# A change to a kernel

A Trainium2 kernel in Tile. Each change is traced through the code before it is run; then its result is given, and at the end why.

## The inputs

From the reference program:

~~~python
D_MODEL = 1024
BATCH = 1
SEQ = 1024
DEPTH = 1
CHUNK = 128
GM_GROUPS = 8
GM_WIDTH = 512
GM_GROUP_DIM = GM_WIDTH // GM_GROUPS
N_HEADS = 8
N_KV_HEADS = 2
HEAD_DIM = 64
Q_PER_KV = N_HEADS // N_KV_HEADS
Q_WIDTH = N_HEADS * HEAD_DIM
KV_WIDTH = N_KV_HEADS * HEAD_DIM
WINDOW = 128
BLOCK = 128
N_BRANCH = 2
D_FF = ((-(-8 * D_MODEL // 3) + 255) // 256) * 256
IN_WIDTH = 2 * GM_WIDTH + Q_WIDTH + 2 * KV_WIDTH + N_BRANCH * D_MODEL
N_MOD = 6
EPS = 1e-6
NEG_INF = -1e30
kernel_name = "hybrid_gmlp_swa_alibi_adaln_encoder"
_drawn_inputs = setup_inputs
def setup_inputs(seed: int = 0) -> dict:
    key = jax.random.key(seed)
    ks = jax.random.split(key, 20)
    f32 = jnp.float32
    def nrm(k, shape, scale):
        return jax.random.normal(k, shape, f32) * scale
    def gain(k, shape):
        return 1.0 + 0.02 * jax.random.normal(k, shape, f32)
    L, D = DEPTH, D_MODEL
    return {
        "x": nrm(ks[0], (BATCH, SEQ, D), 1.0),
        "c": nrm(ks[1], (BATCH, D), 1.0),
        "w_ada": nrm(ks[2], (L, D, N_MOD * D), 0.5 * D ** -0.5),
        "b_ada": nrm(ks[3], (L, N_MOD * D), 0.02),
        "norm1_g": gain(ks[4], (L, D)),
        "w_in": nrm(ks[5], (L, D, IN_WIDTH), D ** -0.5),
        "gm_v_g": gain(ks[6], (L, GM_WIDTH)),
        "gm_w_s": nrm(ks[7], (L, GM_GROUPS, CHUNK, CHUNK), CHUNK ** -0.5),
        "gm_b_s": gain(ks[8], (L, GM_GROUPS, CHUNK)),
        "q_norm_g": gain(ks[9], (L, HEAD_DIM)),
        "k_norm_g": gain(ks[10], (L, HEAD_DIM)),
        "attn_sink": nrm(ks[11], (L, N_HEADS), 0.5),
        "w_a": nrm(ks[12], (L, GM_WIDTH, D), GM_WIDTH ** -0.5),
        "w_b": nrm(ks[13], (L, Q_WIDTH, D), Q_WIDTH ** -0.5),
        "w_o": nrm(ks[14], (L, D, D), D ** -0.5),
        "norm2_g": gain(ks[15], (L, D)),
        "w_ffn_in": nrm(ks[16], (L, D, 2 * D_FF), D ** -0.5),
        "w_ffn_out": nrm(ks[17], (L, D_FF, D), D_FF ** -0.5),
    }
def setup_inputs(seed=0):
    import zlib
    import numpy as np
    out = dict(_drawn_inputs(seed))
    spreads = {}
    factors = {'b_ada': 2.792,
     'norm1_g': 8.0,
     'gm_v_g': 8.0,
     'gm_b_s': 8.0,
     'q_norm_g': 8.0,
     'k_norm_g': 8.0,
     'attn_sink': 8.0,
     'norm2_g': 8.0}
    for name, (base, spread) in spreads.items():
        noise = np.random.default_rng([zlib.crc32(name.encode()), seed]).standard_normal(out[name].shape)
        drawn = base * np.exp(spread * noise) if base else spread * noise
        out[name] = __import__('jax').numpy.asarray(drawn.astype(out[name].dtype))
    for name, factor in factors.items():
        out[name] = (out[name] * factor).astype(out[name].dtype)
    return out
~~~

## The kernel

This version passes the check below. Parts that the changes do not touch are left out, as marked.

~~~python
from contextlib import ExitStack
import concourse.bass as bass
import concourse.tile as tile
from concourse import mybir
from concourse.masks import make_identity
from concourse._compat import with_exitstack
F32 = mybir.dt.float32
F32R = mybir.dt.float32r
BF16 = mybir.dt.bfloat16
AF = mybir.ActivationFunctionType
ALU = mybir.AluOpType
AX = mybir.AxisListType
PSUM = bass.MemoryType.PSUM
P = 128
D = 1024
S = 1024
KT = D // P
HALF = 512
NT = HALF // P
# ... lines 20 to 23 left out
NH = 8
NKV = 2
QPK = NH // NKV
DFF = 2816
NF = DFF // P
EPS = 1e-6
NEG = -1e30
UNIT = 1024
FA, FB, FC = 2, 1, 4
@with_exitstack
def kernel_body(
    ctx: ExitStack,
# ... lines 36 to 51 left out
    w_gate: bass.AP,
    w_up: bass.AP,
    w_out: bass.AP,
    outT: bass.AP,
):
# ... lines 57 to 59 left out
        def __init__(self, eng):
            self.eng = eng
        def __getattr__(self, name):
            f = getattr(self.eng, name)
            def call(*args, **kw):
                ins = f(*args, **kw)
                if in_order[0]:
                    tc.keep_in_program_order(ins)
                return ins
            return call
    V, A, G, T = (Engine(e) for e in (nc.vector, nc.scalar, nc.gpsimd, nc.tensor))
    pool = lambda name, bufs=1, **kw: tc.tile_pool(name=name, bufs=bufs, **kw)
    const = ctx.enter_context(pool("const"))
    wpool = ctx.enter_context(pool("wpool", 3))
    hpool = ctx.enter_context(pool("hpool", 4))
    mid = ctx.enter_context(pool("mid", 8))
# ... lines 76 to 89 stand in the diff
    def stream(tag):
        return t2.tile([P, 512], F32, tag=tag, name=nm(tag), bufs=2)
    def midt(dt, shape):
        return mid.tile([P, 2048], dt, tag="mid", name=nm("mid")).rearrange(
            "p (a b) -> p a b", a=shape
        )
    def hid():
        return hpool.tile([P, 2048], F32R, tag="h", name=nm("h")).rearrange(
            "p (a b) -> p a b", a=4
        )
    def sm(n, name):
        return small.tile([P, n], F32, tag=name, name=nm(name))
    def load(dst, src):
        tc.keep_in_program_order(nc.sync.dma_start(dst, src))
    def store(dst, src):
        nc.gpsimd.dma_start(dst, src)
    def after(ins, prev):
        if prev is not None:
            tc.add_manual_dep(
                ins.ins, prev.ins.name,
                mybir.DependencyInfo(mybir.DependencyClass.NoSync, mybir.DependencyReason.DATA),
                reason="issue order")
        return ins
    def raw_unit(src):
        r = wpool.tile([P, UNIT], F32, tag="raw", name=nm("raw"))
        load(r, src)
        return r
    def unit(src, eng=None, raw=None):
        r = raw if raw is not None else raw_unit(src)
        h = wpool.tile([P, UNIT], F32R, tag="wh", name=nm("wh"))
        l = wpool.tile([P, UNIT], F32R, tag="wl", name=nm("wl"))
        A.copy(h, r)
        (eng or V).tensor_tensor(l, r, h.bitcast(F32), op=ALU.subtract)
        return h, l
    def mm3(out, a, b, first, last):
        T.matmul(out, a[0], b[0], start=first, stop=False)
        T.matmul(out, a[0], b[1], start=False, stop=False)
        T.matmul(out, a[1], b[0], start=False, stop=last)
# ... lines 128 to 134 left out
    V.tensor_scalar(zeros, ones, 0.0, None, op0=ALU.mult)
# ... lines 136 to 140 left out
    def load_cond():
        crow = wpool.tile([P, UNIT], F32, tag="raw", name="crow")[0:1, :]
# ... lines 143 to 145 left out
    def silu_rows(crow):
        pcs = [at_bank() for _ in range(2)]
        for i, pc in enumerate(pcs):
            T.matmul(pc, ones[0:1, :], crow[:, i * 512 : (i + 1) * 512], start=True, stop=True)
        return pcs
    def silu_cond(pcs):
        for i, pc in enumerate(pcs):
            A.activation(silu_c[:, i * 512 : (i + 1) * 512], pc, AF.Silu)
    mod = const.tile([P, 48], F32, tag="mod", name="mod")
    acc_mod = const.tile([P, 48], F32, tag="acc_mod", name="acc_mod")
    SH1, SC1, GT1, SH2, SC2, GT2 = (8 * i for i in range(6))
    def ada_dot(r, col):
        V.scalar_tensor_tensor(
            out=r, in0=r, scalar=1.0, in1=silu_c, op0=ALU.mult, op1=ALU.mult,
            accum_out=acc_mod[:, col : col + 1],
        )
    def ada_end(col, gain=None):
        o = mod[:, col : col + 1]
        if gain is None:
            V.tensor_scalar(o, acc_mod[:, col : col + 1], bada[:, col : col + 1],
                            0.5 if GT1 <= col < SH2 else 1.0, op0=ALU.add, op1=ALU.mult)
        else:
            V.scalar_tensor_tensor(
                out=o, in0=acc_mod[:, col : col + 1], scalar=badap[:, col : col + 1],
                in1=gain, op0=ALU.add, op1=ALU.mult,
            )
    def ada_pair(k):
        r = midt(F32, 2)
        load(r.rearrange("p a b -> p (a b)"), w_ada1[k])
        return r
    x1d = dram.tile([D, S], F32, tag="x1d", name="x1d")
    NP = NF // 2
    wS = dram.tile([NP, P, 4 * HALF], F32, tag="wS", name="wS")
    tA = dram.tile([NP, P, 4 * HALF], F32, tag="tA", name="tA")
    tB = dram.tile([NP, P, 4 * HALF], F32, tag="tB", name="tB")
    apool_ctx = ExitStack()
    apool = apool_ctx.enter_context(pool("apool"))
    attp = apool_ctx.enter_context(pool("attp", 6))
# ... lines 184 to 189 left out
    bias = apool.tile([P, NH, 384], BF16, tag="bias", name="bias")
    def attention_constants():
        load(rows, rowv.partition_broadcast(P))
        tc.keep_in_program_order(V.scalar_tensor_tensor(
            out=gqk, in0=gq, scalar=HD ** -0.5, in1=gk, op0=ALU.mult, op1=ALU.mult))
# ... lines 195 to 197 left out
        G.iota(d0, pattern=[[1, 384]], base=-P, channel_multiplier=-1,
               allow_small_or_imprecise_dtypes=True)
        V.tensor_scalar(d1, d0, -1.0, None, op0=ALU.mult)
        V.tensor_tensor(d0, d0, d1, op=ALU.max)
        V.tensor_scalar(d1, d0, float(P), NEG, op0=ALU.is_gt, op1=ALU.mult)
# ... lines 203 to 211 left out
        T.matmul(bank, zero, one.unsqueeze(1).to_broadcast([P, 4, P]), start=True, stop=False)
# ... lines 213 to 239 left out
        V.scalar_tensor_tensor(out=dst, in0=src, scalar=mod[:, sc + k : sc + k + 1], in1=rb,
                               op0=ALU.mult, op1=ALU.mult)
        A.activation(hH, dst, AF.Identity, bias=shift)
        V.scalar_tensor_tensor(out=hL, in0=dst, scalar=shift, in1=hH.bitcast(F32),
                               op0=ALU.add, op1=ALU.subtract)
    def split(src, dh, dl, eng=None):
        A.copy(dh, src)
        (eng or V).tensor_tensor(dl, src, dh.bitcast(F32), op=ALU.subtract)
# ... lines 248 to 276 left out
    def k_transpose(i, kds):
        n = len(kds)
        pt = at_bank()
        for h in range(NKV):
            for a, kd in enumerate(kds):
                o = (h * n + a) * P
                T.transpose(pt[:, o : o + P], kd[:, h].rearrange("p a b -> p (a b)"), ident)
        src = pt[:, : NKV * n * P].rearrange("p (h t) -> p h t", h=NKV)
        cols = slice(i * P, (i + n) * P)
        A.copy(kbuf[:, 0, :, cols], src)
        V.tensor_tensor(kbuf[:, 1, :, cols], src, kbuf[:, 0, :, cols].bitcast(F32), op=ALU.subtract)
    def q_norm(q):
        qq = tmp()
        A.activation(qq, q, AF.Square)
        ms = sm(NH, "qms")
        V.tensor_reduce(out=ms, in_=qq.rearrange("p (h d) -> p h d", d=HD), axis=AX.X, op=ALU.add)
        V.tensor_scalar(ms, ms, 1.0 / HD, EPS, op0=ALU.mult, op1=ALU.add)
        r = sm(NH, "qrs")
        G.tensor_tensor(r, ms, nhalf[:, :NH], op=ALU.pow)
        return r
    def q_scale(q, r):
        q3 = q.rearrange("p (h d) -> p h d", d=HD)
        V.tensor_tensor(q3, q3, r.unsqueeze(2).to_broadcast([P, NH, HD]), op=ALU.mult)
        out = []
        for g in range(2):
            qg = q3[:, g * 4 : g * 4 + 4, :]
            qhl = attp.tile([P, 512], F32R, tag="pt", name=nm("qhl"), bufs=6)
            q4 = qhl.rearrange("p (h a d) -> p h a d", a=2, d=HD)
            split(qg, q4[:, :, 0, :], q4[:, :, 1, :])
            out.append(qhl)
        return out
    def q_transpose(qhls, qdst):
        for g, qhl in enumerate(qhls):
            pt = at_bank()
            for j in range(4):
                T.transpose(pt[:, j * P : (j + 1) * P].bitcast(F32R),
                            qhl[:, j * P : (j + 1) * P], identr)
            A.copy(qdst[:, g * 4 : g * 4 + 4, :], pt.rearrange("p (h t) -> p h t", t=P))
# ... lines 315 to 319 left out
    def scores(b, koff, kv, qs):
        lo, nsb, c0 = window(b, koff)
        n = nsb * P
        kc = slice(lo * P, lo * P + n)
        mx = sm(QPK, "mx")
        lbs = []
        for j in range(QPK):
            h = kv * QPK + j
            ps = at_bank()
            T.matmul(ps[:, :n], qs[:, h, :], kbuf[:, 0, kv, kc], start=True, stop=False)
            T.matmul(ps[:, :n], qs[:, h, :], kbuf[:, 1, kv, kc], start=False, stop=True)
            lb = attp.tile([P, 384], F32, tag="lb", name=nm("lb"), bufs=8)[:, :n]
            V.tensor_tensor_reduce(
                out=lb, in0=ps[:, :n], in1=bias[:, h, c0 : c0 + n], op0=ALU.add,
                op1=ALU.max, scale=1.0, scalar=-3.0e38, accum_out=mx[:, j : j + 1],
            )
            lbs.append(lb)
        hs = slice(kv * QPK, (kv + 1) * QPK)
        nmx = sm(QPK, "nmx")
        V.scalar_tensor_tensor(out=nmx, in0=mx, scalar=-1.0, in1=nsink[:, hs],
                               op0=ALU.mult, op1=ALU.min)
        es = sm(QPK, "es")
        V.tensor_tensor(es, sinkb[:, hs], nmx, op=ALU.add)
        return lbs, nmx, es
    def exps(lbs, nmx, es):
        den = sm(QPK, "den")
        for j in range(QPK):
            act[0] = after(A.activation(lbs[j], lbs[j], AF.Exp, bias=nmx[:, j : j + 1],
                                        accum_out=den[:, j : j + 1]), act[0])
        act[0] = after(A.activation(es, es, AF.Exp), act[0])
        return den
    def normalise(lbs, es, den):
        V.tensor_tensor(den, den, es, op=ALU.add)
        V.reciprocal(den, den)
        for j in range(QPK):
            V.tensor_scalar(lbs[j], lbs[j], den[:, j : j + 1], None, op0=ALU.mult)
    def transposed(lbs):
        pts = []
        for c in range(0, lbs[0].shape[-1], P):
            pt = at_bank()
            for j in range(QPK):
                T.transpose(pt[:, j * P : (j + 1) * P], lbs[j][:, c : c + P], ident)
            pH = attp.tile([P, 512], F32R, tag="pt", name=nm("pH"), bufs=6)
            pL = attp.tile([P, 512], F32R, tag="pt", name=nm("pL"), bufs=6)
            split(pt, pH, pL)
            pts.append((pH, pL))
        return pts
    def values(b, koff, kv, pts, vts, i, oH, oL):
        lo = window(b, koff)[0]
        po = at_bank()
        for sb, pt in enumerate(pts):
            vt = vts[lo + sb]
            for e in range(2):
                T.matmul(po, vt[:, kv, :], pt[e], start=sb + e == 0,
                         stop=sb == len(pts) - 1 and e == 1)
        rows = slice(kv * HD, (kv + 1) * HD)
        rest = slice((1 - kv) * HD, (2 - kv) * HD)
        o = stream("xs")[rows, :]
        A.copy(o, po[rest, :])
# ... lines 379 to 384 stand in the diff
    h2m = []
    h_next = []
    early = []
    sums = []
    ada_queue = (
        [(GT1 + i, None) for i in range(8)]
        + [(SC2 + i, g2c[:, i : i + 1]) for i in range(8)]
        + [(SH2 + i, None) for i in range(8)]
        + [(GT2 + i, None) for i in range(8)]
    )
    def ada_next(n):
        for _ in range(n):
            if ada_queue:
                col, gain = ada_queue.pop(0)
                ada_dot(raw_unit(w_ada2[col - GT1]), col)
                ada_end(col, gain)
    def x_rows(hf, k):
        return xT[k * P : (k + 1) * P, hf * HALF : (hf + 1) * HALF]
    def half(hf):
        base = hf * NT
        koff = 0 if hf == 0 else NT - 1
        if hf == 0:
            in_order[0] = True
            xt = [midt(F32, 1) for _ in range(3)]
            xt = [xt[k // 3][:, 0, k % 3 * 640 : (k % 3 + 1) * 640] for k in range(KT)]
            hl4 = midt(F32R, 16)
# ... lines 411 to 416 left out
            wq0, wk0 = raw_unit(w_q[0]), raw_unit(w_kv[0])
            cond = silu_rows(crow)
            ss = ss_tile()
            sqs = [midt(F32, 1)[:, 0, :] for _ in range(3)]
            for k in range(KT):
                sq = sqs[k // 3][:, k % 3 * 640 : (k % 3 + 1) * 640]
                A.activation(sq, xt[k], AF.Square)
# ... lines 424 to 430 left out
            wq = unit(None, G, wq0)
# ... lines 432 to 434 left out
            rb = ss_tile()
            A.copy(rb[:, :HALF], spread(rcol[0], NT))
            V.tensor_copy(rb[:, HALF:], spread(rcol[0][:, NT : NT + 1], 1))
            wk = unit(None, G, wk0)
# ... lines 439 to 442 left out
        nkv = NT + 1 - 2 * hf
        qps = [mm_bank() for _ in range(NT)]
        kbk = [at_bank() for _ in range(3)]
        if hf == 0:
# ... lines 447 to 451 left out
        for k in range(KT):
            if hf == 0:
                x = xt[k]
                h4 = hl4[:, k, :]
                sh = mod[:, SH1 + k : SH1 + k + 1]
                if k < KT - 1:
                    r = ada_pair(k + 1)
                V.scalar_tensor_tensor(out=x, in0=x, scalar=mod[:, SC1 + k : SC1 + k + 1], in1=rb,
                                       op0=ALU.mult, op1=ALU.mult)
                ada_end(SH1 + k)
                A.activation(hH[k // 4][:, k % 4, :], x[:, :HALF], AF.Identity, bias=sh)
                A.activation(h4, x[:, HALF:], AF.Identity, bias=sh)
                A.activation(x[:, HALF:], x[:, HALF:], AF.Identity, bias=sh)
                G.tensor_tensor(hl4[:, KT + k, :], x[:, HALF:], h4.bitcast(F32), op=ALU.subtract)
                if k < KT - 1:
                    ada_dot(r[:, 0, :], SC1 + k + 1)
                V.scalar_tensor_tensor(out=hL[k // 4][:, k % 4, :], in0=x[:, :HALF], scalar=sh,
                                       in1=hH[k // 4][:, k % 4, :].bitcast(F32),
                                       op0=ALU.add, op1=ALU.subtract)
# ... lines 471 to 473 left out
            elif k == 0:
                wq, wk = early.pop(0), early.pop(0)
            if k == 4:
                wk = unit(w_kv[1], V)
            if k % 2 == 1 and k < KT - 1:
                wq_next = unit(w_q[(k + 1) // 2], G)
            sts = [(hH[k // 4][:, k % 4, t * P : (t + 1) * P], hL[k // 4][:, k % 4, t * P : (t + 1) * P])
                   for t in range(NT)]
            ksts = sts + [(hl4[:, k, :], hl4[:, KT + k, :])] if hf == 0 else sts[1:]
            oq, ok = (k % 2) * 512, (k % 4) * 256
            q_parts = [(qps[t], sts[t], wq, oq, 512, True, True) for t in range(NT)]
            k_parts = [(kps[t], ksts[t], wk, ok, 256, hf == 1 or t == 4, hf == 1 or t % 2 or t == 4)
# ... lines 486 to 510 left out
        kraw, banks = [], []
# ... lines 512 to 529 left out
        def prepare(eng=G):
            if srcs:
                units.append(unit(srcs.pop(0), eng))
# ... lines 533 to 580 left out
        kdt = mid.tile([P, 2048], F32, tag="mid", name=nm("kd")).rearrange(
            "p (t h a d) -> p t h a d", h=NKV, a=2, d=HD)
# ... lines 583 to 603 left out
        work = [(i, kv) for i in range(NT) for kv in range(NKV)]
# ... lines 605 to 617 left out
        for t in range(NT):
            (A.copy if t % 2 else V.tensor_copy)(vgs[t], vps[t])
        den = exps(*sc)
        prepare(G)
        pts = None
        for s in range(nw):
# ... lines 624 to 630 left out
            if s == nw - 1:
                for vg in vgs:
                    act[0] = after(A.activation(vg, vg, AF.Gelu_apprx_tanh), act[0])
                for t, vg in enumerate(vgs):
                    V.tensor_tensor_reduce(
                        out=stream("hs"), in0=vg, in1=vg, op0=ALU.mult, op1=ALU.add,
                        scale=1.0, scalar=0.0, accum_out=vr[:, t : t + 1])
                V.tensor_scalar(vr, vr, 1.0 / GW, EPS, op0=ALU.mult, op1=ALU.add)
                G.tensor_tensor(vr, vr, nhalf[:, :NT], op=ALU.pow)
            if s:
                i, kv = work[s - 1]
                values(base + i, koff, kv, pts, vts, i, oH, oL)
            if s == nw - 1:
                for vg in vgs:
                    V.tensor_tensor(vg, vg, vgain, op=ALU.mult)
# ... lines 646 to 648 left out
        for t, vg in enumerate(vgs):
            cs = slice(t * HD, (t + 1) * HD)
            v3 = vg.rearrange("p (g d) -> p g d", d=HD)
            A.activation(vH[:, :, cs], v3, AF.Identity, scale=vr[:, t : t + 1])
            V.scalar_tensor_tensor(
                out=vL[:, :, cs], in0=v3, scalar=vr[:, t : t + 1], in1=vH[:, :, cs].bitcast(F32),
                op0=ALU.mult, op1=ALU.subtract)
            if t == 1:
                i, kv = work[-1]
                values(base + i, koff, kv, pts, vts, i, oH, oL)
                fill(99)
        for t in range(NT):
            act[0] = after(A.activation(ut[:, t, :], ut[:, t, :], AF.Gelu_apprx_tanh), act[0])
        prepare()
        ws = units[8]
        for gp in range(GROUPS // 2):
            pg = at_bank()
            for e in range(2):
                g = 2 * gp + e
                wc = slice(g * P, (g + 1) * P)
                mm3(pg[:, e * 256 : (e + 1) * 256], (ws[0][:, wc], ws[1][:, wc]),
                    (vH[:, g, :], vL[:, g, :]), True, True)
            for e in range(2):
                g = 2 * gp + e
                uu = ut[:, :, g * HD : (g + 1) * HD]
                V.scalar_tensor_tensor(
                    out=uu, in0=pg[:, e * 256 : (e + 1) * 256].rearrange("p (n d) -> p n d", d=HD),
                    scalar=bsT[:, g : g + 1], in1=uu, op0=ALU.add, op1=ALU.mult,
                )
        def gate_act(pg):
            sg = tmp()
            A.activation(sg, pg, AF.Tanh, scale=0.5)
            return sg
        sgs = [gate_act(pg) for pg in gates0]
        prepare()
        for ct in range(4):
            pt = at_bank()
            for t in range(NT):
                T.transpose(pt[:, t * P : (t + 1) * P], ut[:, t, ct * P : (ct + 1) * P], ident)
# ... lines 688 to 690 left out
        for d in range(KT):
            if d % 4 == 0:
                mH[d // 4] = midt(F32R, 4)
                mL[d // 4] = midt(F32R, 4)
            ms = []
            in_order[0] = d < 2
            if d > 1:
                wg2 = unit(w_gb[d])
                wab = unit(w_ab[d], G)
                wg1 = unit(w_ga[d])
# ... lines 701 to 703 left out
            for (wg, o, br) in ((wg2, 512, (oH, oL)), (wg1, 0, (gH, gL))):
                sg = gate_act(gate(wg)) if d > 1 else sgs.pop(0)
                pb = mm_bank()
                for k in range(4):
                    kc = slice(o + k * P, o + (k + 1) * P)
                    mm3(pb, (wab[0][:, kc], wab[1][:, kc]),
                        (br[0][:, k, :], br[1][:, k, :]), k == 0, k == 3)
                V.scalar_tensor_tensor(out=sg, in0=sg, scalar=1.0, in1=pb, op0=ALU.add, op1=ALU.mult)
                ms.append(sg)
            G.tensor_tensor(ms[0], ms[0], ms[1], op=ALU.add)
            split(ms[0], mH[d // 4][:, d % 4, :], mL[d // 4][:, d % 4, :])
            in_order[0] = False
            if d > 1:
                ada_next(2 + hf)
            if hf == 0:
                xk = stream("hs")
                load(xk, x_rows(1, d))
                if d == 0:
                    ssn = ss_tile()[:, :HALF]
# ... lines 723 to 728 stand in the diff
        else:
            h2[0] = dst
            x1B.extend([midt(F32, 4), midt(F32, 4)])
            h2m.extend([midt(F32, 4), midt(F32, 4)])
        ss = ss_tile()[:, :HALF]
        wo_next = unit(w_o[0])
        for d in range(KT):
            wo = wo_next
            if d < KT - 1:
# ... lines 738 to 743 stand in the diff
            load(xr, x_rows(hf, d))
            pw = mm_bank()
            for k in range(KT):
                kc = slice(k * P, (k + 1) * P)
                mm3(pw, (wo[0][:, kc], wo[1][:, kc]),
                    (mH[k // 4][:, k % 4, :], mL[k // 4][:, k % 4, :]), k == 0, k == KT - 1)
            if d == 0:
                rb = spread(rcol[1 + hf], NT)
            hi, lo = (t[d // 4][:, d % 4, :] for t in dst)
            modulate(xk, rb, d, SC1 if hf == 0 else SC2, SH1 if hf == 0 else SH2, hi, lo,
                     xk if hf == 0 else h2m[d // 4][:, d % 4, :])
            x1 = tmp() if hf == 0 else x1B[d // 4][:, d % 4, :]
            V.scalar_tensor_tensor(out=x1, in0=pw, scalar=mod[:, GT1 + d : GT1 + d + 1], in1=xr,
                                   op0=ALU.mult, op1=ALU.add)
            sumsq(x1, d == 0, ss)
            store(x1d[d * P : (d + 1) * P, hf * HALF : (hf + 1) * HALF], x1)
        if hf == 0:
            col_rstd(ss, NT, rcol[2])
# ... lines 762 to 776 stand in the diff
    def dma(dst, src):
        nc.sync.dma_start(dst, src)
    def wtiles(n=UNIT):
        h = wpool.tile([P, UNIT], F32R, tag="wh", name=nm("wh"))
# ... lines 781 to 798 stand in the diff
                SS[f] = mid.tile([P, 2048], F32, tag="mid", name=nm("ws"))
                s = SS[f]
                V.tensor_tensor(s[:, Q : 2 * Q], r[:, :Q], r[:, Q:], op=ALU.add)
                V.scalar_tensor_tensor(out=s[:, :Q], in0=s[:, Q : 2 * Q], scalar=-1.0, in1=g[:, :Q],
                                       op0=ALU.mult, op1=ALU.subtract)
            elif u == 2:
                s = SS[f]
                V.tensor_tensor(s[:, 2 * Q : 3 * Q], g[:, :Q], r[:, :Q], op=ALU.add)
                V.tensor_tensor(s[:, 3 * Q :], g[:, Q:], s[:, :Q], op=ALU.subtract)
            return
# ... lines 809 to 852 stand in the diff
        elif i == 5:
            v = keep[f, "v"]
            V.tensor_tensor(v, c, v, op=ALU.add)
            A.activation(v, v, AF.Silu)
        else:
            if t == 0:
                hidden[e] = [mid.tile([P, 2048], F32, tag="mid", name=nm("hid")) for _ in range(2)]
            o = hidden[e][0]
            V.scalar_tensor_tensor(out=o[:, 2 * t * Q : (2 * t + 1) * Q], in0=a, scalar=-1.0,
                                   in1=keep[f, "s"], op0=ALU.mult, op1=ALU.mult)
            V.scalar_tensor_tensor(out=o[:, (2 * t + 1) * Q : (2 * t + 2) * Q], in0=keep[f, "c"],
                                   scalar=-1.0, in1=keep[f, "v"], op0=ALU.mult, op1=ALU.mult)
    def hidden_sums(f):
        e, t = divmod(f, 2)
        o, n = hidden[e]
        b = [o[:, i * Q : (i + 1) * Q] for i in range(4)]
        d = [n[:, i * Q : (i + 1) * Q] for i in range(4)]
        if t == 0:
            V.tensor_tensor(d[0], b[0], b[1], op=ALU.subtract)
            return
        V.scalar_tensor_tensor(out=d[1], in0=d[0], scalar=-1.0, in1=b[3], op0=ALU.mult,
                               op1=ALU.subtract)
        V.tensor_tensor(d[2], b[3], b[1], op=ALU.subtract)
        V.scalar_tensor_tensor(out=d[3], in0=d[1], scalar=-1.0, in1=b[2], op0=ALU.mult,
                               op1=ALU.subtract)
        store(tA[e], o)
# ... lines 879 to 1003 stand in the diff
        def finish(i, d, bank):
            gt = mod[:, GT2 + d : GT2 + d + 1]
            if i == 0:
                A.copy(c1[:, d, :], bank)
            elif i == 1:
                o = acc[0][0][:, d, :]
                V.scalar_tensor_tensor(out=o, in0=bank, scalar=gt, in1=o, op0=ALU.mult, op1=ALU.add)
                put(0, 0, d)
            elif i == 2:
                V.tensor_tensor(e7[:, d, :], bank, c1[:, d, :], op=ALU.add)
            elif i == 3:
                V.tensor_tensor(e4[:, d, :], bank, c1[:, d, :], op=ALU.add)
                o = acc[0][1][:, d, :]
                V.scalar_tensor_tensor(out=o, in0=c1[:, d, :], scalar=gt, in1=o, op0=ALU.mult,
                                       op1=ALU.add)
            elif i == 4:
                V.tensor_tensor(e4[:, d, :], e4[:, d, :], bank, op=ALU.subtract)
            elif i == 5:
                for hf, x in enumerate((e4, e7)):
                    V.tensor_tensor(x[:, d, :], bank, x[:, d, :], op=ALU.add)
            else:
                o = acc[0][1][:, d, :]
                V.scalar_tensor_tensor(out=o, in0=bank, scalar=gt, in1=o, op0=ALU.mult, op1=ALU.add)
                put(0, 1, d)
        def second_row(d):
            for hf, x in enumerate((e4, e7)):
                o = acc[1][hf][:, d, :]
                V.scalar_tensor_tensor(out=o, in0=x[:, d, :], scalar=ngt[:, d : d + 1], in1=o,
                                       op0=ALU.mult, op1=ALU.add)
# ... lines 1033 to 1055 stand in the diff
            if i == 6 and e < 4:
                second_row(e)
def _layout(inputs):
    import numpy as np
    def ft(w):
        k, n = w.shape
        return w.reshape(k // 128, 128, n // 128, 128).transpose(2, 1, 0, 3).reshape(n // 128, 128, k)
    def tm(w, kk):
        k, n = w.shape
        return w.reshape(k // 128 // kk, kk, 128, n).transpose(0, 2, 1, 3).reshape(-1, 128, kk * n)
    def col(v):
        return v.reshape(-1, 128).T
    a = {k: np.asarray(v) for k, v in inputs.items()}
    x = a["x"][0]
    xt = x.T
    w_in = a["w_in"][0]
    w_b = a["w_b"][0].reshape(2, 4, 64, 1024).transpose(1, 0, 2, 3).reshape(512, 1024)
    w_f = a["w_ffn_in"][0]
    ada = a["w_ada"][0].T.reshape(6, 8, 128, 1024)
    out = {
        "xT": xt,
        "c": a["c"][0],
        "cols": np.concatenate([col(a["b_ada"][0]), col(a["norm1_g"][0]), col(a["norm2_g"][0]),
                                a["gm_b_s"][0].T], axis=1),
# ... lines 1080 to 1092 left out
        "w_gate": ft(w_f[:, :2816]),
        "w_up": ft(w_f[:, 2816:]),
        "w_out": a["w_ffn_out"][0].reshape(22, 128, 1024),
    }
    return {k: np.ascontiguousarray(v) for k, v in out.items()}
def kernel(**inputs):
# ... lines 1099 to 1105 left out
    for name, a in _layout(inputs).items():
        arrays[f"in_{name}_dram"] = a
        args.append(nc.dram_tensor(f"in_{name}_dram", a.shape, _mybir.dt.from_np(a.dtype), kind="ExternalInput").ap())
    args.append(nc.dram_tensor("out_0_dram", (1024, 1024), _mybir.dt.float32, kind="ExternalOutput").ap())
# ... lines 1110 to 1113 left out
    return _np.ascontiguousarray(got.T)[None]
~~~

## The check

Each version is built for the chip and then run in the instruction-level simulator with its race detector on. The run must end, and the outputs must be finite and agree with the reference within bounds. A version can fail by a data race, a semaphore race, a deadlock, NaN or inf, wrong values, a read of memory that it has not written, or a refusal by the build. The simulator fills memory that was never written with NaN and refuses most reads of bytes that still belong to an earlier tile. Tile gives a tile its slot at its first write; tiles of one tag take their slots in the order in which the code first writes them, while other ready work may be reordered; a deadlock over slots is found when the kernel is built.

## Change 1, to the kernel above

~~~diff
--- before.py
+++ after.py
@@ -76,14 +76,18 @@
     t2 = ctx.enter_context(pool("t2", 4))
     small = ctx.enter_context(pool("small", 4))
     dram = ctx.enter_context(tc.tile_pool(name="dram", bufs=1, space=bass.MemoryType.DRAM))
-    psum = ctx.enter_context(pool("psum", 4, space=PSUM))
+    psum_ctx = ExitStack()
+    psum = psum_ctx.enter_context(pool("psum", 4, space=PSUM))
     n_names = [0]
     def nm(s):
         n_names[0] += 1
         return f"{s}_{n_names[0]}"
     def mm_bank():
         return psum.tile([P, 512], F32, tag="mm", name=nm("mm"))
+    spare = []
     def at_bank():
+        if spare:
+            return spare[0]()
         return psum.tile([P, 512], F32, tag="at", name=nm("at"))
     def tmp(dt=F32):
         return t2.tile([P, 512], dt, tag="t2", name=nm("t2"))
@@ -379,6 +383,23 @@
         V.tensor_tensor(o, po[rows, :], o, op=ALU.add)
         cols = slice(i * P, (i + 1) * P)
         split(o.rearrange("p (j t) -> p j t", t=P), oH[rows, :, cols], oL[rows, :, cols], G)
+    EARLY = 6
+    firsts, raw2 = {}, []
+    ffn_ctx = ExitStack()
+    fps = []
+    def open_ffn():
+        apool_ctx.close()
+        fp = ffn_ctx.enter_context(pool("ffn"))
+        fps.append(fp)
+        for part in range(2):
+            t = fp.tile([P, 2048], F32R, tag=f"b22{'hl'[part]}", name=nm("first"))
+            firsts[part] = t
+    def first_unit(i):
+        r = raw_unit(w_gate[EARLY - 2 + i])
+        h, l = (firsts[p][:, i * UNIT : (i + 1) * UNIT] for p in range(2))
+        A.copy(h, r)
+        V.tensor_tensor(l, r, h.bitcast(F32), op=ALU.subtract)
+        return h, l
     halo_v = {}
     x1B = []
     h2 = [None, None]
@@ -723,6 +744,9 @@
                 sumsq(xk, d == 0, ssn)
         if hf == 0:
             col_rstd(ssn, NT, rcol[1])
+        if hf == 1:
+            assert not ada_queue
+            open_ffn()
         dst = [[hid(), hid()], [hid(), hid()]]
         if hf == 0:
             h_next.extend(dst)
@@ -738,6 +762,13 @@
                 wo_next = unit(w_o[d + 1])
             elif hf == 0:
                 early.extend([unit(w_q[0], V), unit(w_kv[0], G)])
+            else:
+                early.extend([unit(w_gate[0], V), unit(w_gate[1], V)])
+                raw2.append(raw_unit(w_gate[2]))
+            if hf == 1 and d in (2, 4):
+                early.append(first_unit(d // 2 - 1))
+            if hf == 0 and d in (2, 5):
+                ada_next(1)
             xk = stream("hs")
             load(xk, x_rows(1, d) if hf == 0 else x1d[d * P : (d + 1) * P, :HALF])
             xr = stream("xs")
@@ -762,15 +793,16 @@
         sums.append(ss)
     half(0)
     half(1)
-    ada_next(99)
-    apool_ctx.close()
-    fp = ctx.enter_context(pool("ffn"))
+    psum_ctx.close()
+    fp = fps[0]
+    fpsum = ctx.enter_context(pool("fpsum", 1, space=PSUM))
     Q = HALF
+    def bank(i):
+        return fpsum.tile([P, 512], F32, tag=f"k{i}", name=nm(f"k{i}"))
     def fpt(name):
-        return fp.tile([P, 2048], F32R, tag=name, name=name).rearrange("p (a b) -> p a b", a=4)
+        return fp.tile([P, 2048], F32R, tag=name, name=nm(name)).rearrange("p (a b) -> p a b", a=4)
     B11, B21 = ((h2[0][0][q], h2[0][1][q]) for q in range(2))
-    B22, T1, T2 = ((fpt(f"{n}h"), fpt(f"{n}l")) for n in ("b22", "tt1", "tt2"))
-    T3, T4 = ((midt(F32R, 4), midt(F32R, 4)) for _ in range(2))
+    T1, T2 = ((fpt(f"{n}h"), fpt(f"{n}l")) for n in ("tt1", "tt2"))
     def split2(src, h, l):
         A.copy(h, src)
         V.tensor_tensor(l, src, h.bitcast(F32), op=ALU.subtract)
@@ -781,18 +813,20 @@
         l = wpool.tile([P, UNIT], F32R, tag="wl", name=nm("wl"))
         return h[:, :n], l[:, :n]
     RG, RU, SS, U = {}, {}, {}, {}
+    def gate_raw(f):
+        r = wpool.tile([P, UNIT], F32, tag="raw", name=nm("raw"))
+        dma(r, w_gate[f])
+        return r
     def load_gate(f):
         if f < NF:
-            RG[f] = wpool.tile([P, UNIT], F32, tag="raw", name=nm("raw"))
-            dma(RG[f], w_gate[f])
+            RG[f] = gate_raw(f)
+        else:
+            fetch(f - NF)
     def load_up(f):
         if f < NF:
             RU[f] = fp.tile([P, UNIT], F32, tag="ru", name=nm("ru"))
             dma(RU[f], w_up[f])
-    def prep(n, part):
-        f, u = divmod(n, 4)
-        if f >= NF:
-            return
+    def prep(f, u, part):
         g, r = RG[f], RU.get(f)
         if part == 0:
             if u == 1:
@@ -809,44 +843,46 @@
         src = r[:, Q:] if u == 3 else g
         if u in (1, 2):
             src = SS[f][:, (u - 1) * UNIT : u * UNIT]
-        U[n] = wtiles(UNIT if u < 3 else Q)
-        split2(src, *U[n])
+        U[f, u] = wtiles(UNIT if u < 3 else Q)
+        split2(src, *U[f, u])
         if u == 2:
             load_gate(f + 3)
         if u == 3:
             load_up(f + 1)
-    STEPS = ((0, 0, B11, "a", True), (0, 1, B21, "b", True), (1, 0, T2, "a", False),
-             (1, 1, T1, "c", True), (2, 0, T3, "a", False), (2, 1, B22, "c", False),
-             (3, 0, T4, "a", False))
+    STEPS = ((0, 0, "B11", "a", True), (0, 1, "B21", "b", True), (1, 0, "T2", "a", False),
+             (1, 1, "T1", "c", True), (2, 0, "T3", "a", False), (2, 1, "B22", "c", False),
+             (3, 0, "T4", "a", False))
+    BLK = {"B11": B11, "B21": B21, "T1": T1, "T2": T2}
     banks, keep, hidden = {}, {}, {}
     def product(f, i):
         u, part, t, b, first = STEPS[i]
+        t = BLK[t]
         if first:
-            banks[f, b] = mm_bank() if b == "a" else at_bank()
-        bank = banks[f, b]
-        w = U[4 * f + u]
+            banks[f, b] = bank({"a": f % 6, "b": 6 if f < EARLY else 6 + f % 2, "c": 6 + f % 2}[b])
+        o = banks[f, b]
+        w = U[f, u]
         for k in range(4):
             ks = slice(part * Q + k * P, part * Q + (k + 1) * P)
             h, l = w[0][:, ks], w[1][:, ks]
             x, y = t[0][:, k, :], t[1][:, k, :]
             for j, (p, q) in enumerate(((h, x), (h, y), (l, x))):
-                T.matmul(bank, p, q, start=first and k + j == 0, stop=k == 3 and j == 2,
+                T.matmul(o, p, q, start=first and k + j == 0, stop=k == 3 and j == 2,
                          skip_group_check=True)
     def evict(f, i):
         a, b, c = (banks.get((f, x)) for x in "abc")
         e, t = divmod(f, 2)
         if i == 0:
-            keep[f, "s"] = tmp()
+            keep[f, "s"] = stream("hs") if f in (4, 5) else tmp()
             A.copy(keep[f, "s"], a)
         elif i == 1:
             s = keep[f, "s"]
             V.tensor_tensor(s, b, s, op=ALU.add)
             A.activation(s, s, AF.Silu)
         elif i == 2:
-            keep[f, "v"] = tmp()
+            keep[f, "v"] = stream("xs")
             A.copy(keep[f, "v"], a)
         elif i == 3:
-            keep[f, "c"] = stream("hs")
+            keep[f, "c"] = stream("xs")
             A.copy(keep[f, "c"], c)
         elif i == 4:
             V.tensor_tensor(keep[f, "c"], a, keep[f, "c"], op=ALU.add)
@@ -879,125 +915,184 @@
         store(tB[e], n)
     wo_raw = {}
     def load_out(e):
-        if e < NP:
-            wo_raw[e] = mid.tile([P, 2048], F32, tag="mid", name=nm("wo"))
-            for t in range(2):
-                dma(wo_raw[e][:, t * UNIT : (t + 1) * UNIT], w_out[2 * e + t])
-    def out_sums(e):
+        wo_raw[e] = mid.tile([P, 2048], F32, tag="mid", name=nm("wo"))
+        for t in range(2):
+            dma(wo_raw[e][:, t * UNIT : (t + 1) * UNIT], w_out[2 * e + t])
+    def out_sums(e, part):
         w = wo_raw[e]
         a11, a21, a12, a22 = (w[:, i * Q : (i + 1) * Q] for i in range(4))
-        G.tensor_tensor(a22, a21, a22, op=ALU.add)
-        G.tensor_tensor(a21, a11, a21, op=ALU.add)
-        G.tensor_tensor(a11, a22, a11, op=ALU.add)
-        G.tensor_tensor(a12, a11, a12, op=ALU.add)
+        if part == 0:
+            V.tensor_tensor(a22, a21, a22, op=ALU.add)
+            V.tensor_tensor(a21, a11, a21, op=ALU.add)
+            return
+        V.tensor_tensor(a11, a22, a11, op=ALU.add)
+        V.tensor_tensor(a12, a11, a12, op=ALU.add)
         store(wS[e], w)
-    def second_half(rb, k):
-        m1, m2 = h2m[0][:, k, :], h2m[1][:, k, :]
-        sh1, sh2 = (mod[:, SH2 + k + 4 * q : SH2 + k + 4 * q + 1] for q in range(2))
-        x = [tmp(), stream("hs")]
-        for q in range(2):
-            V.scalar_tensor_tensor(out=x[q], in0=x1B[q][:, k, :],
-                                   scalar=mod[:, SC2 + k + 4 * q : SC2 + k + 4 * q + 1],
-                                   in1=rb, op0=ALU.mult, op1=ALU.mult)
-        d = stream("xs")
-        V.tensor_tensor(d, m1, x[0], op=ALU.subtract)
-        A.copy(T1[0][:, k, :], d)
-        V.tensor_tensor(T1[1][:, k, :], d, T1[0][:, k, :].bitcast(F32), op=ALU.subtract)
-        t = x[0]
-        V.scalar_tensor_tensor(out=t, in0=x[1], scalar=sh2, in1=d, op0=ALU.add, op1=ALU.add)
-        A.copy(T2[0][:, k, :], t)
-        V.tensor_tensor(T2[1][:, k, :], t, T2[0][:, k, :].bitcast(F32), op=ALU.subtract)
-        A.activation(B22[0][:, k, :], x[1], AF.Identity, bias=sh2)
-        V.scalar_tensor_tensor(out=B22[1][:, k, :], in0=x[1], scalar=sh2,
-                               in1=B22[0][:, k, :].bitcast(F32), op0=ALU.add, op1=ALU.subtract)
-        V.scalar_tensor_tensor(out=m1, in0=t, scalar=sh1, in1=m1, op0=ALU.subtract,
-                               op1=ALU.subtract)
-        V.scalar_tensor_tensor(out=m2, in0=t, scalar=sh2, in1=m2, op0=ALU.subtract,
-                               op1=ALU.subtract)
-    EARLY = 3
-    order = [(f, 0) for f in range(EARLY)]
-    order += [(f, u) for f in range(NF) for u in range(1 if f < EARLY else 0, 4)]
-    steps = [(f, i) for f in range(EARLY) for i in range(2)]
-    steps += [(f, i) for f in range(NF) for i in range(2 if f < EARLY else 0, 7)]
+    X0, X1 = x1B
+    SHA = lambda k: mod[:, SH2 + k : SH2 + k + 1]
+    chain = []
+    def scaled(x, k, col, rb):
+        V.scalar_tensor_tensor(out=x[:, k, :], in0=x[:, k, :], scalar=mod[:, SC2 + col : SC2 + col + 1],
+                               in1=rb, op0=ALU.mult, op1=ALU.mult)
+    def low(src, t, k):
+        V.tensor_tensor(t[1][:, k, :], src, t[0][:, k, :].bitcast(F32), op=ALU.subtract)
+    def t1_sum(k):
+        V.tensor_tensor(X0[:, k, :], h2m[0][:, k, :], X0[:, k, :], op=ALU.subtract)
+        A.copy(T1[0][:, k, :], X0[:, k, :])
+    def t2_sum(k):
+        V.scalar_tensor_tensor(out=X0[:, k, :], in0=X1[:, k, :], scalar=SHA(k + 4),
+                               in1=X0[:, k, :], op0=ALU.add, op1=ALU.add)
+        A.copy(T2[0][:, k, :], X0[:, k, :])
+    def t34_sum(q, k):
+        m = h2m[q][:, k, :]
+        V.scalar_tensor_tensor(out=m, in0=X0[:, k, :], scalar=SHA(k + 4 * q), in1=m,
+                               op0=ALU.subtract, op1=ALU.subtract)
+        A.copy(BLK[("T3", "T4")[q]][0][:, k, :], m)
+    def b22_low(k):
+        t = BLK["B22"]
+        V.scalar_tensor_tensor(out=t[1][:, k, :], in0=X1[:, k, :], scalar=SHA(k + 4),
+                               in1=t[0][:, k, :].bitcast(F32), op0=ALU.add, op1=ALU.subtract)
+    def b22_high(k):
+        A.activation(BLK["B22"][0][:, k, :], X1[:, k, :], AF.Identity, bias=SHA(k + 4))
+    def chain_12(rb):
+        for k in range(4):
+            chain.append(lambda k=k: scaled(X0, k, k, rb))
+            chain.append(lambda k=k: t1_sum(k))
+            chain.append(lambda k=k: scaled(X1, k, k + 4, rb))
+            if k:
+                chain.append(lambda k=k: low(X0[:, k - 1, :], T2, k - 1))
+            chain.append(lambda k=k: low(X0[:, k, :], T1, k))
+            chain.append(lambda k=k: t2_sum(k))
+        chain.append(lambda: low(X0[:, 3, :], T2, 3))
+    def chain_rest():
+        def new_block(name):
+            if name == "B22":
+                BLK[name] = (fpt("b22h"), fpt("b22l"))
+                for k in range(4):
+                    b22_high(k)
+            else:
+                BLK[name] = (midt(F32R, 4), midt(F32R, 4))
+        for name, q in (("T3", 0), ("B22", None), ("T4", 1)):
+            for k in range(4):
+                if q is None:
+                    chain.append(lambda k=k: (k or new_block("B22"), b22_low(k)))
+                    continue
+                chain.append(lambda k=k, q=q, name=name: (k or new_block(name), t34_sum(q, k)))
+                if k:
+                    chain.append(lambda k=k, q=q, name=name:
+                                 low(h2m[q][:, k - 1, :], BLK[name], k - 1))
+            if q is not None:
+                chain.append(lambda q=q, name=name: low(h2m[q][:, 3, :], BLK[name], 3))
+    def run_chain(n):
+        for _ in range(n):
+            if chain:
+                chain.pop(0)()
+    order = [(f, u) for f in range(NF) for u in range(1 if f < EARLY else 0, 4)]
+    steps = [(f, i) for f in range(NF) for i in range(2 if f < EARLY else 0, 7)]
     place = {fu: n for n, fu in enumerate(order)}
     parts = [(fu, p) for fu in order for p in range(2)]
     done = [0]
     def prepare(to, n=99):
         while n and done[0] < min(len(parts), 2 * to + 2):
             (f, u), p = parts[done[0]]
-            prep(4 * f + u, p)
+            prep(f, u, p)
             done[0] += 1
             n -= 1
+    def out_row(e, t, d):
+        return w_out[2 * e + t][:, d * Q : (d + 1) * Q]
+    def blk(x, i):
+        return lambda e: x[e][:, i * Q : (i + 1) * Q]
+    OUT = (
+        (lambda e: out_row(e, 0, 0), blk(tA, 0), 1, True),
+        (lambda e: out_row(e, 1, 0), blk(tA, 2), 1, False),
+        (blk(wS, 1), blk(tB, 2), 0, True),
+        (lambda e: out_row(e, 1, 1), blk(tB, 3), 0, False),
+        (blk(wS, 3), blk(tB, 0), 1, True),
+        (blk(wS, 0), blk(tB, 1), 1, False),
+        (blk(wS, 2), blk(tA, 3), 1, False),
+    )
+    work = [(i, e) for i in range(7) for e in range(NP)]
+    raws, ready = {}, {}
+    outp = []
+    def fetch(n):
+        if n < len(work):
+            i, e = work[n]
+            if outp:
+                r = outp[0].tile([P, UNIT], F32, tag="raw2", name=nm("raw2"))
+            else:
+                r = wpool.tile([P, UNIT], F32, tag="raw", name=nm("raw"))
+            raws[n] = r
+            dma(r[:, :Q], OUT[i][0](e))
+            dma(r[:, Q:], OUT[i][1](e))
+    def split_step(n):
+        if n < len(work):
+            ready[n] = wtiles()
+            split2(raws[n], *ready[n])
     with tc.manual_schedule():
-        for f in range(EARLY):
-            load_gate(f)
+        U[4, 0], U[5, 0], U[0, 0], U[1, 0] = early
+        g3 = gate_raw(3)
+        load_gate(0)
         load_up(0)
-        prepare(1)
         product(0, 0)
+        U[2, 0] = wtiles()
+        split2(raw2[0], *U[2, 0])
+        spare.append(lambda: bank(7))
         col_rstd(sums[1], NT, rcol[3])
         evict(0, 0)
+        load_gate(1)
         product(0, 1)
+        evict(0, 1)
+        U[3, 0] = wtiles()
+        split2(g3, *U[3, 0])
+        load_gate(2)
+        product(1, 0)
         rb = spread(rcol[3], NT)
-        evict(0, 1)
-        second_half(rb, 0)
-        prepare(2)
-        for k, (f, i) in enumerate(((1, 0), (1, 1), (2, 0))):
+        evict(1, 0)
+        prepare(0, 1)
+        chain_12(rb)
+        for f in range(1, EARLY):
+            for i in range(2):
+                if (f, i) == (1, 0):
+                    continue
+                product(f, i)
+                run_chain(3)
+                evict(f, i)
+                if i and f == 2:
+                    prepare(0)
+                if i and f > 2:
+                    prepare(1, 1)
+        run_chain(99)
+        prepare(1)
+        chain_rest()
+        for f, i in steps:
             product(f, i)
-            evict(f, i)
-            second_half(rb, k + 1)
-        prepare(3)
-        product(2, 1)
-        evict(2, 1)
-        prepare(4, 1)
-        for s, (f, i) in enumerate(steps):
-            if s < 2 * EARLY:
-                continue
-            product(f, i)
-            if s - 2 * EARLY < 2:
-                for k in range(4):
-                    t, m = (T3, T4)[s - 2 * EARLY], h2m[s - 2 * EARLY]
-                    split2(m[:, k, :], t[0][:, k, :], t[1][:, k, :])
-            if (f, i) == (0, 4):
-                load_out(0)
+            if chain:
+                run_chain(5)
             u = place[f, STEPS[i][0]]
             prepare(u + 2, 2 if i == 6 or f < EARLY else 1)
             evict(f, i)
             if i == 6:
                 hidden_sums(f)
+            if f > 1 and i == 3:
                 if f % 2 == 0:
-                    out_sums(f // 2)
-                    load_out(f // 2 + 1)
-        acc = [[midt(F32, 4) for _ in range(2)] for _ in range(2)]
-        for q in range(2):
-            for hf in range(2):
-                dma(acc[q][hf], x1d[q * HALF : (q + 1) * HALF, hf * HALF : (hf + 1) * HALF]
-                    .rearrange("(a p) t -> p a t", p=P))
+                    load_out(f // 2 - 1)
+                else:
+                    out_sums(f // 2 - 1, 0)
+            if f > 1 and i == 6 and f % 2:
+                out_sums(f // 2 - 1, 1)
+            if f == NF - 1 and i > 4:
+                split_step(i - 5)
+        ffn_ctx.close()
+        outp.append(ctx.enter_context(pool("outp", 12)))
+        load_out(NP - 1)
+        for n in range(3, 12):
+            fetch(n)
+        acc = [[None, None], [None, None]]
         c1, e7, e4 = (midt(F32, 4) for _ in range(3))
-        def out_row(e, t, d):
-            return w_out[2 * e + t][:, d * Q : (d + 1) * Q]
-        def blk(x, i):
-            return lambda e: x[e][:, i * Q : (i + 1) * Q]
-        OUT = (
-            (lambda e: out_row(e, 0, 0), blk(tA, 0), 0, True),
-            (lambda e: out_row(e, 1, 0), blk(tA, 2), 0, False),
-            (blk(wS, 1), blk(tB, 2), 1, True),
-            (lambda e: out_row(e, 1, 1), blk(tB, 3), 1, False),
-            (blk(wS, 3), blk(tB, 0), 2, True),
-            (blk(wS, 0), blk(tB, 1), 2, False),
-            (blk(wS, 2), blk(tA, 3), 2, False),
-        )
-        work = [(i, e) for i in range(7) for e in range(NP)]
-        raws, ready = {}, {}
-        def fetch(n):
-            if n < len(work):
-                i, e = work[n]
-                r = raws[n] = wpool.tile([P, UNIT], F32, tag="raw", name=nm("raw"))
-                dma(r[:, :Q], OUT[i][0](e))
-                dma(r[:, Q:], OUT[i][1](e))
-        def split_step(n):
-            if n < len(work):
-                ready[n] = wtiles()
-                split2(raws[n], *ready[n])
+        def load_acc(q, hf):
+            acc[q][hf] = midt(F32, 4)
+            dma(acc[q][hf], x1d[q * HALF : (q + 1) * HALF, hf * HALF : (hf + 1) * HALF]
+                .rearrange("(a p) t -> p a t", p=P))
         def put(q, hf, d):
             dma(outT[(4 * q + d) * P : (4 * q + d + 1) * P, hf * HALF : (hf + 1) * HALF],
                 acc[q][hf][:, d, :])
@@ -1033,23 +1128,34 @@
                 put(1, hf, d)
         ngt = sm(4, "ngt")
         V.tensor_scalar(ngt, mod[:, GT2 + 4 : GT2 + 8], -1.0, None, op0=ALU.mult)
-        for n in range(3):
-            fetch(n)
-        for n in range(2):
-            split_step(n)
+        def step_mm(n, d):
+            i, e = work[n]
+            _, _, b, first = OUT[i]
+            w = ready[n]
+            ds, ts = slice(d * P, (d + 1) * P), slice(Q, 2 * Q)
+            for j, (p, q) in enumerate(((0, 0), (0, 1), (1, 0))):
+                T.matmul(sets[b][d], w[p][:, ds], w[q][:, ts], start=first and e + j == 0,
+                         stop=e == NP - 1 and j == 2, skip_group_check=True)
         sets = {}
         for n, (i, e) in enumerate(work):
             _, _, b, first = OUT[i]
             if e == 0 and first:
-                sets[b] = [at_bank() if b == 1 else mm_bank() for _ in range(4)]
-            w = ready.pop(n)
-            for d in range(4):
-                ds, ts = slice(d * P, (d + 1) * P), slice(Q, 2 * Q)
-                for j, (p, q) in enumerate(((0, 0), (0, 1), (1, 0))):
-                    T.matmul(sets[b][d], w[p][:, ds], w[q][:, ts], start=first and e + j == 0,
-                             stop=e == NP - 1 and j == 2, skip_group_check=True)
+                sets[b] = [bank(4 * b + d) for d in range(4)]
+            last = n == len(work) - 1
+            if n < len(work) - 2:
+                for d in range(4):
+                    step_mm(n, d)
+            elif last:
+                for d in range(4):
+                    for m in (n - 1, n):
+                        step_mm(m, d)
             split_step(n + 2)
-            fetch(n + 3)
+            fetch(n + 12)
+            if i == 0 and e in (2, 3):
+                out_sums(NP - 1, e - 2)
+            if n in (8, 14, 20, 26):
+                m = (8, 14, 20, 26).index(n)
+                load_acc(m // 2, m % 2)
             if e == NP - 1:
                 for d in range(4):
                     finish(i, d, sets[b][d])
~~~

### Trace

1. Hunks in order.
 - PSUM: `psum` moves to `psum_ctx`; `at_bank` may be redirected through `spare`.
 - New `open_ffn` and `first_unit`: `apool` closes and `ffn` opens inside `half(1)`; tags `b22h`/`b22l` hold two weight units first.
 - `half`: `assert not ada_queue`, `early` gains four units, `raw2` one raw tile, two extra `ada_next(1)`.
 - After the halves: `psum` closes, `fpsum` has tags k0..k7 with one buffer each; T3, T4 and B22 become late blocks in `BLK`.
 - `prep`, `product`, `evict`: `U[f, u]`, new bank map, `keep` in t2/hs/xs.
 - `out_sums` moves to V in two parts; `second_half` becomes `chain` closures on X0, X1.
 - Output phase: fetches begin inside the FFN, `outp` has 12 buffers, bank sets are 4b+d, `acc` loads late, last two steps interleave.

2. Is `ada_queue` empty at the assert? It has 4*8 = 32 entries. Half 0 pops 2 for d=2..7, 12; its output loop pops 1 at d=2 and d=5, 14; half 1 pops 3 for six d, 18, total 32. The GT1 columns lead the queue and are gone within the first 12. The removed `ada_next(99)` has nothing left to do.

3. Does `early` unpack in the right order? Half 1 pops two at k=0, leaving it empty. At d=2 and d=4 it appends `first_unit(0)` and `first_unit(1)`, weights `w_gate[4]` and `w_gate[5]`; at d=7 it appends units 0 and 1. `U[4, 0], U[5, 0], U[0, 0], U[1, 0] = early` matches.

4. Does closing `apool` early lose a live tile? After `open_ffn` the printed loop touches wo (wpool), mH/mL, x1B and h2m (mid), dst (hpool), streams and tmp. `ss` and `rcol` were used after the close in the old code too. `sumsq`, now after the close, is left out. The printed uses of attention tiles precede the close.

5. Slots of wh (3). At d=7: wo7, g0, g1, the last two taking wo5 and wo6, whose products are issued. `U[2, 0]` takes wo7's slot; `U[3, 0]` takes g0's, issued after `product(0, 1)`. U[0,1] at f=2 takes g1's; U[0,2] at f=4 takes U[2,0]'s; U[0,3] after `product(0, 2)` takes U[3,0]'s. U[1,1] at (0,4) takes U[0,1]'s after its last use at (0,3). For f≥6 six steps prepare one part and i=6 two, 8 parts for 4 units, so each unit precedes its product. At (21,5) `split_step(0)` takes U[21,1]'s slot, at (21,6) the next takes U[21,2]'s. No cycle.

6. Slots of raw (3). g0, g1, raw2; g3 takes g0's, RG[0] takes g1's, RG[1] takes raw2's after its split is issued, RG[2] takes g3's after its split. RG[3] loads after `prep(0, 2, 1)`, when RG[0] has had its last read. At f=19, 20, 21 `load_gate(f + 3)` calls `fetch(0..2)`; its names `work`, `OUT`, `outp` are defined before the schedule. It reads tA[0..2], stored long before.

7. Does the early phase overfill PSUM? a-banks are 0..5 for f=0..5 and stay live; b is bank 6; bank 7 serves `col_rstd` and `spread`. If `rb` lives in bank 7, its readers are `scaled`, all in `chain_12`. That chain has 5+6+6+6+1 = 24 entries; nine calls of `run_chain(3)` give 27, so it is over before f=1's "c" claims bank 7. Whether `col_rstd` needs two banks at once is left out. For f=0 "c" is bank 6, after `evict(5, 1)`. For f≥6, b and c share one tag, but b is read at evict 1 and c starts at i=3. One bank per group keeps `start` from clearing another group's bits, which the Trainium skill's PSUM page says happens per whole bank and quadrant.

8. Is chain arithmetic kept in place? `low(X0, T1, k)` precedes `t2_sum(k)`, which overwrites X0 with X1+sh+d; `low(..., T2, k - 1)` reads that value. T3 and T4 compute (t − shift) − m as before. X1 stays scaled for B22. Each operand is SBUF, or at most one from PSUM, within the VectorE rule.

9. Are late blocks ready? `chain_rest` has 8+4+8 = 20 entries, 5 per step after the product. T3 (8) is done by two calls, before `product(0, 4)`; B22 (12) within three, before `product(0, 5)`; T4 (20) after four, before `product(0, 6)`. B22's reuse of tag b22h follows `product(5, 1)`, the last read of the first units.

10. Mid (8). Half 1 ends with mH/mL 4, x1B 2, h2m 2; mH/mL are then free. At T3: X0, X1, h2m 2, SS[0] at most, T3 2 = 7. At T4, X1 and h2m[0] are done: X0, h2m[1], T3 2, T4 2 = 6, with SS[1] 7. At (0,6) X0 and h2m[1] are finished: 4 + SS + hidden 2 = 7. Later peak: T3/T4 4, hidden 2, wo 1, SS 1 = 8. The new SS at (4,4) waits for a store issued at (3,6); SS[f] is spent before SS[f+1]. Full, yet every claim waits only on earlier work.

11. t2, hs, xs: s for f=0..3 fills t2's four, f=4,5 fill hs's two; f=6 takes f=0's, last read at evict(0,6). v and c fill xs, and the next v at (f+1,2) follows evict(f,6).

12. Output. ffn is b22 16 KiB, T1/T2 32, ru 4 = 52 KiB; outp is 12*4 = 48, in its place. At most about ten raw2 tiles are live. wo[10] is summed at n=2, 3; its wS[10] is fetched as n=32 at trip 20, wS[0] at trip 10. c1, e7, e4, wo[10] and four acc make 8 mid slots. acc loads at n=8, 14, 20, 26 precede uses at 21, 43 and i=6. Final: n=75 skips its products, n=76 issues both for each d; `stop` falls at e=10; both ready pairs survive since `split_step(n + 2)` is empty there. Banks 4..7 reopen at i=4 after `finish(1)` has read them.

13. Weighing: no fault was reached. The riskiest access is the bank-7 `rb` held through the early products, closed by `"b": 6 if f < EARLY` and `run_chain(99)`. Some risk remains in the unprinted bodies of `col_rstd` and `sumsq` and in the full mid pool. A pass is expected.

Verdict before the run: it passes the check (chance of passing: 80 in 100).

### Result

The version passed the check.

## Why change 1 passed

A near version read memory that it had not written, or went out of bounds:

~~~text
RuntimeError: Attempt to read data for sbuf tensor mid_1145_5958 (id: 875) accessed memory that's potentially conflicting with
  - mid_1026_5246 (line 97, id: 780)
~~~

From that version to this one:

~~~diff
--- before.py
+++ after.py
@@ -1068,5 +1068,5 @@
             product(f, i)
             if chain:
-                run_chain(5 if i == 2 else 4)
+                run_chain(5)
             u = place[f, STEPS[i][0]]
             prepare(u + 2, 2 if i == 6 or f < EARLY else 1)
~~~

The tightest place is the count of `chain_rest` entries before T4 is multiplied. The code decides it: `chain` holds 8 entries for T3, 4 for B22 and 8 for T4, 20 in all, and `product(f, i)` runs before `run_chain(5)` at each step. Calls after (0, 2), (0, 3), (0, 4) and (0, 5) reach 5, 10, 15 and 20. T3 needs 8 before `product(0, 4)` and has 10; B22 needs 12 before `product(0, 5)` and has 15; T4 needs 20 before `product(0, 6)` and has exactly 20. There is no slack.

In the near version `run_chain(5 if i == 2 else 4)` reaches 5, 9, 13 and 17. Entries 18 to 20 come too late: the `t34_sum` of T4 for k=3 and `low` for k=2 and k=3. `product(0, 6)` is then emitted first, so nothing makes it wait for writes that the code issues after it. Its matmuls meet the missing low slice at k=2 first, so `mid_1145_5958` is likely T4's low tile; the message does not name T4. The `mid` name fits `midt`, and the message says that the bytes still conflict with the earlier `mid_1026_5246`.

On a chip. No chip run of this version is shown, and a pass in the simulator leaves that open.

The trace in hindsight. The forecast was right. Step 9 decided it: its 20 entries, 5 per step, and "T4 (20) after four, before `product(0, 6)`" are the count that the near version breaks by three. Recounts agree for the 32 `ada_queue` pops, the 24 entries of `chain_12` against 27 run, and the eight `mid` slots. Step 9 did not say that T4's margin is zero, and step 13 named `rb` in bank 7 as the riskiest access instead. Steps 4 and 7 rested on left-out bodies of `sumsq`, `col_rstd` and `spread`; the pass settles for the simulator the doubts about those and about the full `mid` pool.

To carry over. When block preparation is spread as queued closures between products, total the closures run before each product and compare with the last one writing that product's block, since a read emitted before its write waits for nothing.
